# A change to a kernel

A Trainium2 kernel in raw Bass. Each change is traced through the code before it is run; then its result is given, and at the end why.

## The inputs

From the reference program:

~~~python
D_MODEL = 1024
BATCH = 1
SEQ = 256
DEPTH = 2
CTX_LEN = 256
GRID_W = 64
ROPE_BASE = 10000.0
NORM_EPS = 1e-6
LN_EPS = 1e-5
NEG_INF = -1e30
N_MOD = 9
FFN_RES = 0.5
D_FF = 2816
A_HEADS = 8
A_KV_HEADS = 2
A_HEAD_DIM = 64
A_WINDOW = 128
A_BLOCK = 128
B_CH = 512
B_KERNEL = 31
A_Q_W = A_HEADS * A_HEAD_DIM
A_KV_W = A_KV_HEADS * A_HEAD_DIM
AB_IN_W = A_Q_W + 2 * A_KV_W + 2 * B_CH
AB_OUT_W = A_Q_W + B_CH
C_HEADS = 8
C_Q_LORA = 256
C_KV_LORA = 256
C_NOPE = 128
C_ROPE = 64
C_V = 128
C_BLOCK = 128
kernel_name = "hybrid_prefix_dit_macaron_block"
_drawn_inputs = setup_inputs
def setup_inputs(seed: int = 0) -> dict:
    key = jax.random.key(seed)
    ks = jax.random.split(key, 32)
    f32 = jnp.float32
    n_even = (DEPTH + 1) // 2
    n_odd = DEPTH // 2
    def w(k, shape, fan_in, gain=1.0):
        return jax.random.normal(k, shape, f32) * (gain * fan_in ** -0.5)
    def ones_noise(k, shape):
        return 1.0 + 0.02 * jax.random.normal(k, shape, f32)
    def small(k, shape):
        return 0.02 * jax.random.normal(k, shape, f32)
    return {
        "x": jax.random.normal(ks[0], (BATCH, SEQ, D_MODEL), f32),
        "c": jax.random.normal(ks[1], (BATCH, D_MODEL), f32),
        "ctx": jax.random.normal(ks[2], (BATCH, CTX_LEN, D_MODEL), f32),
        "c_ctx": jax.random.normal(ks[3], (D_MODEL,), f32),
        "w_mod": w(ks[4], (DEPTH, D_MODEL, N_MOD * D_MODEL), D_MODEL, 0.5),
        "b_mod": small(ks[5], (DEPTH, N_MOD * D_MODEL)),
        "g_norm": ones_noise(ks[6], (DEPTH, 3, D_MODEL)),
        "ffn_w_in": w(ks[7], (DEPTH, 2, D_MODEL, 2 * D_FF), D_MODEL),
        "ffn_w_out": w(ks[8], (DEPTH, 2, D_FF, D_MODEL), D_FF),
        "ab_w_in": w(ks[9], (n_even, D_MODEL, AB_IN_W), D_MODEL),
        "a_sink": 0.5 * jax.random.normal(ks[10], (n_even, A_HEADS), f32),
        "b_w_dw": w(ks[11], (n_even, B_KERNEL, B_CH), B_KERNEL),
        "b_b_dw": small(ks[12], (n_even, B_CH)),
        "b_ln_g": ones_noise(ks[13], (n_even, B_CH)),
        "b_ln_b": small(ks[14], (n_even, B_CH)),
        "ab_w_out": w(ks[15], (n_even, AB_OUT_W, D_MODEL), AB_OUT_W),
        "c_w_dq": w(ks[16], (n_odd, D_MODEL, C_Q_LORA), D_MODEL),
        "c_g_q": ones_noise(ks[17], (n_odd, C_Q_LORA)),
        "c_w_uq": w(ks[18], (n_odd, C_Q_LORA, C_HEADS * (C_NOPE + C_ROPE)), C_Q_LORA),
        "c_w_dkv": w(ks[19], (n_odd, D_MODEL, C_KV_LORA + C_ROPE), D_MODEL),
        "c_g_kv": ones_noise(ks[20], (n_odd, C_KV_LORA)),
        "c_w_uk": w(ks[21], (n_odd, C_KV_LORA, C_HEADS * C_NOPE), C_KV_LORA),
        "c_w_uv": w(ks[22], (n_odd, C_KV_LORA, C_HEADS * C_V), C_KV_LORA),
        "c_w_o": w(ks[23], (n_odd, C_HEADS * C_V, D_MODEL), C_HEADS * C_V),
        "g_final": ones_noise(ks[24], (D_MODEL,)),
    }
def setup_inputs(seed=0):
    import zlib
    import numpy as np
    out = dict(_drawn_inputs(seed))
    spreads = {}
    factors = {'b_mod': 2.697,
     'g_norm': 8.0,
     'a_sink': 8.0,
     'b_b_dw': 28.725,
     'b_ln_g': 37.213,
     'b_ln_b': 41.964,
     'c_g_q': 8.0,
     'c_g_kv': 22.354,
     'g_final': 23.341}
    for name, (base, spread) in spreads.items():
        noise = np.random.default_rng([zlib.crc32(name.encode()), seed]).standard_normal(out[name].shape)
        drawn = base * np.exp(spread * noise) if base else spread * noise
        out[name] = __import__('jax').numpy.asarray(drawn.astype(out[name].dtype))
    for name, factor in factors.items():
        out[name] = (out[name] * factor).astype(out[name].dtype)
    return out
~~~

## The kernel

This version passes the check below. Parts that the changes do not touch are left out, as marked.

~~~python
from contextlib import ExitStack
import numpy as np
import concourse.bass as bass
from concourse import mybir
P = 128
D = 1024
DT = D // P
LAT, CTX = 256, 256
TOK = LAT + CTX
D_FF = 2816
GROUPS = (8, 8, 6)
SLAB = 2048
HALF = SLAB // 2
HEADS = 8
A_DIM, A_KV, B_CH, TAPS = 64, 2, 512, 31
CT = B_CH // P
PAD = TAPS // 2
NOPE, ROPE, C_V, LORA = 128, 64, 128, 256
N_MOD = 9
MODT = N_MOD * DT
GRID_W = 64
NORM_EPS, LN_EPS = 1e-6, 1e-5
NEG = -1e30
# ... lines 24 to 30 stand in the diff
N_SLABS = W_FFN3 + FFN_SLABS
FFN_W = (W_FFN0, W_FFN1, W_FFN2, W_FFN3)
FFN_STEPS = sum(GROUPS)
FFN_OUTS = 4 * len(GROUPS)
B_FFN = (0, FFN_OUTS + 4, 2 * FFN_OUTS + 4, 3 * FFN_OUTS + 8)
B_AB = FFN_OUTS
B_MLA = 3 * FFN_OUTS + 4
MOD_FIRST = 2 * DT
MOD_STEPS = FFN_SLABS - 4
MOD_PHASES = ((0, 1, 2, 3, 4), (0, 1, 2, 3, 4), (1,), ())
# ... lines 41 to 56 left out
V_G, V_BMOD, V_GF = 0, 48, 48 + 2 * MODT
V_BDW = V_GF + DT
# ... lines 59 to 63 left out
V_WDW = V_SINK + HEADS
N_VEC = V_WDW + CT * TAPS
C_ID, C_MASK, C_COS, C_SIN = 0, P, 3 * P, 3 * P + LAT
# ... lines 67 to 69 left out
def build(nc, tokens, cond, cond_cols, vecs, consts, wmod, wstream, out):
# ... lines 71 to 73 left out
    with ExitStack() as ctx:
        def sb(name, shape, dt=F32, where=ctx):
            return where.enter_context(nc.sbuf_tensor(name, shape, dt))
        def sem(name):
            return ctx.enter_context(nc.semaphore(name))
        xT = sb("xT", [P, DT, TOK])
        a_hi = sb("a_hi", [P, DT, TOK], F32R)
        a_lo = sb("a_lo", [P, DT, TOK], F32R)
        h_hi = sb("h_hi", [P, 8, TOK], F32R)
        h_lo = sb("h_lo", [P, 8, TOK], F32R)
        raw = sb("raw", [P, 2, SLAB])
        w_hi = sb("w_hi", [P, 2, SLAB], F32R)
        w_lo = sb("w_lo", [P, 2, SLAB], F32R)
# ... lines 87 to 99 left out
        rdiag = sb("rdiag", [P, 2, P])
# ... lines 101 to 104 left out
        vec = sb("vec", [P, N_VEC])
# ... lines 106 to 111 left out
        scale = sb("scale", [P, 6, 2, DT])
# ... lines 113 to 117 left out
        den = sb("den", [P, 32])
        esink = sb("esink", [P, 32])
        rinv = sb("rinv", [P, 32])
        rv = sb("rv", [P, 4])
        ri = sb("ri", [P, 4], I32)
# ... lines 123 to 128 stand in the diff
        with ExitStack() as first:
            mring = sb("mring", [P, 4, D], where=first)
            cb = sb("cb", [P, 2, D], where=first)
            unread = sb("unread", [P, D], mybir.dt.bfloat16, where=first)
# ... lines 133 to 139 stand in the diff
        l_lo = sb("l_lo", [P, 3, TOK], F32R)
        conv = spare[:].rearrange("p (c n) -> p c n", c=CT)
        ident = cst[:, C_ID:C_ID + P]
# ... lines 143 to 150 left out
        AB_PT = [(x[:, 0], x[:, 1]) for x in (ab_pt_hi, ab_pt_lo)]
# ... lines 152 to 154 left out
        ps = [ctx.enter_context(nc.psum_tensor(f"ps{i}", [P, 512], F32)) for i in range(8)]
        OUTB = 4
        S_BANK, PT_BANK, O_BANK, NORM_BANK = (1, 4, 5), (6, 7), (0, 3), 6
        AB_S_BANK, AB_O_BANK, LN_BANK = (0, 1), 2, 3
        GLU_BANKS = ((4, 5), (6, 7), (4, 5), (4, 5))
# ... lines 160 to 166 left out
        raw_loaded = [sem(f"raw_loaded{i}") for i in range(2)]
        hi_ready = sem("hi_ready")
        lo_ready = sem("lo_ready")
        slab_done = sem("slab_done")
# ... lines 171 to 192 left out
        hhi_ready = sem("hhi_ready")
# ... lines 194 to 201 stand in the diff
        tap_add = sem("tap_add")
        step_done = sem("step_done")
        turned_done = sem("turned_done")
        rinv_ready = sem("rinv_ready")
        spread_done = sem("spread_done")
        spread_copy = sem("spread_copy")
        o_scaled = sem("o_scaled")
# ... lines 209 to 211 left out
        piece_lo = sem("piece_lo")
# ... lines 213 to 230 left out
        lat_copy = sem("lat_copy")
# ... lines 232 to 252 stand in the diff
            return slice(v * LAT, (v + 1) * LAT)
        def one_part(hi, lo, i):
# ... lines 255 to 267 stand in the diff
                n_step += 1
                MLA_SIGNAL.append((step_done, n_step))
# ... lines 270 to 314 left out
        AB_UNITS = ab_units()
        MLA_UNITS = units([(h, ((qt, 0),)) for h in range(HEADS) for qt in range(2)])
        AB_PAIRS = len(AB_UNITS) // 2
# ... lines 318 to 326 stand in the diff
            n = TOK // len(qts)
# ... lines 328 to 405 left out
        def _(pool):
# ... lines 407 to 409 left out
            def split_lo(w, slot):
                pool.wait_ge(hi_ready, w + 1)
                pool.tensor_tensor(w_lo[:, slot], raw[:, slot], w_hi[:, slot].bitcast(F32),
                                   ALU.subtract).then_inc(lo_ready, 1)
            def add_taps(first, last):
                for n in range(first, last):
                    c, tap = add_tap(n)
                    if n == 0:
                        pool.wait_ge(tap_first, 1)
                    if n == TAPS - 1:
                        pool.wait_ge(tap_first, 2)
                    pool.wait_ge(tap_prod, n + 1)
                    if n >= 1:
                        pool.wait_ge(tap_add, n)
                    pool.tensor_tensor(conv[:, c], conv[:, c], tap_slot(n), ALU.add).then_inc(tap_add, 1)
            def out_low(p):
                n = P * len(AB_UNITS[2 * p][1])
                pool.wait_ge(ot_hi, p + 1)
# ... lines 428 to 437 stand in the diff
                    add_taps(at, at + ADDS_AT[i])
                    at += ADDS_AT[i]
                if i >= 8 and i % 2 == 0:
                    out_low((i - 8) // 2)
            pool.wait_ge(lo_ready, W_MLA + 2)
# ... lines 443 to 449 left out
        def _(act):
            def split_hi(w, slot, base, i=None):
                value = 16 * (base // 2 + 1)
                act.wait_ge(raw_loaded[slot], value if i is None else i * 16 + value)
                act.activation(w_hi[:, slot], raw[:, slot], ACT.Copy).then_inc(hi_ready, 1)
# ... lines 455 to 505 left out
            def ffn(s, nt, tail):
                w, f, b = FFN_W[s], s * FFN_STEPS, B_FFN[s]
                for g, size in enumerate(GROUPS):
# ... lines 509 to 522 stand in the diff
                        continue
                    with act.Fori(0, 3, 2) as i:
                        for j in range(2):
                            act.wait_ge(slab_done, i + (w + j + 1))
                            act.wait_ge(raw_loaded[(w + j) % 2], i * 8 + 16 * ((w + j + 2) // 2 + 1))
# ... lines 528 to 588 left out
            def tap_products(first, last):
                for n in range(first, last):
                    c, tap = add_tap(n)
                    if n >= 3:
                        act.wait_ge(tap_add, n - 2)
                    act.activation(tap_slot(n).rearrange("p (v n) -> p v n", v=2), ypad[:, c, :, tap:tap + LAT],
                                   ACT.Copy, scale=vec[:, V_WDW + c * TAPS + tap:V_WDW + c * TAPS + tap + 1]) \
                       .then_inc(tap_prod, 1)
            def first_product(c, tap, bias):
                act.wait_ge(glu_done, c + 1)
                dst, src = conv[:, c].rearrange("p (v n) -> p v n", v=2), ypad[:, c, :, tap:tap + LAT]
                col = vec[:, V_WDW + c * TAPS + tap:V_WDW + c * TAPS + tap + 1]
                if bias:
                    act.activation(dst, src, ACT.Identity, bias=vec[:, V_BDW + c:V_BDW + c + 1],
                                   scale=col).then_inc(tap_first, 1)
# ... lines 604 to 610 stand in the diff
            def ab_high(j):
                bank, tile, (s, value), turn = AB_PIECES[j]
                if turn:
                    act.wait_ge(turned_done, AB_TURN[j])
                else:
                    act.wait_ge(s, value)
                act.activation(h_hi[:, tile], ps[bank][:], ACT.Copy).then_inc(piece_hi, 1)
            act.wait_ge(slab_done, w + 1)
            act.activation(v_rows, ps[1][:], ACT.Copy).then_inc(v_copy, 1)
            split_hi(G0, G0 % 2, G0)
            ab_high(0)
            act.wait_ge(slab_done, w + 2)
            ab_high(1)
# ... lines 624 to 634 stand in the diff
                    n = P * len(units[2 * p][1])
                    r0 = spread_at(p)
                    act.wait_ge(spread_done, p + 1)
                    if p >= 2:
                        act.wait_ge(o_scaled, p - 1)
                    act.activation(rspread[:, p % 2, 0:n], ps[AB_O_BANK][:, r0:r0 + n], ACT.Copy).then_inc(spread_copy, 1)
                if i < len(units):
# ... lines 642 to 645 left out
                    for b, (_, _, c0, width) in enumerate(spans(qts)):
                        col = cols[b]
                        last = act.activation(probs[:, i % 3, c0:c0 + width], ps[AB_S_BANK[i % 2]][:, c0:c0 + width],
                                              ACT.Exp, bias=nmax[:, col:col + 1], scale=A_DIM ** -0.5,
                                              accum_out=den[:, col:col + 1])
                    last.then_inc(exp_done, 1)
# ... lines 652 to 657 stand in the diff
                    if e >= 4:
                        act.wait_ge(pv_done, e // 2 - 1)
                    act.activation(pt_unit(AB_PT[0], e, units[e][1]), pt_bank(e, units[e][1]),
                                   ACT.Copy).then_inc(pt_hi, 1)
                if i >= 7 and i % 2:
                    p = (i - 7) // 2
                    act.wait_ge(o_scaled, p + 1)
                    act.activation(ab_out(h_hi, p), onorm[:, p % 2, 0:P * len(units[2 * p][1])],
# ... lines 666 to 686 stand in the diff
                    at += ADDS_AT[i]
                if i in (LN_UNIT + 3, LN_UNIT + 4):
                    for c in (0, 1) if i == LN_UNIT + 3 else (2, 3):
# ... lines 690 to 692 left out
                        act.activation(sq[:, c % 2], conv[:, c], ACT.Square).then_inc(stat_sq, 1)
            def ln_emit(k):
                for dst in (full[:, k % 2], a_hi[:, 4 + k]):
                    last = act.activation(dst, xn[:, k % 2], ACT.Silu, bias=vec[:, V_LNB + k:V_LNB + k + 1],
# ... lines 697 to 703 stand in the diff
            for i, nt in ((0, LAT), (1, TOK)):
                act.wait_ge(slab_done, w + i + 1)
                for t in range(2):
                    dst = latent_copies[:, 0, t * LAT:(t + 1) * LAT] if i == 0 else latent_copies[:, 1 + t]
                    act.activation(dst, ps[2 * i + t][:, 0:nt], ACT.Copy).then_inc(lat_copy, 1)
# ... lines 709 to 741 left out
        def _(dve):
# ... lines 743 to 747 left out
            def mod_dot(slot, value, n):
                dve.wait_ge(mod_loaded[slot], value)
                dve.wait_ge(mod_first, n + 1)
                dve.tensor_tensor_reduce(unread[:], mring[:, slot], cb[:, 0], 1.0, 0.0,
                                         ALU.mult, ALU.add, stage[:, 0, slot:slot + 1]).then_inc(mod_first, 1)
                dve.tensor_tensor_reduce(mring[:, slot], mring[:, slot], cb[:, 1], 1.0, 0.0, ALU.mult, ALU.add,
                                         stage[:, 1, slot:slot + 1]).then_inc(mod_dots, 1)
# ... lines 755 to 903 left out
            def split_lo(w, slot, i=None):
                dve.wait_ge(hi_ready, w + 1 if i is None else i + (w + 1))
                dve.tensor_tensor(w_lo[:, slot], raw[:, slot], w_hi[:, slot].bitcast(F32),
                                  ALU.subtract).then_inc(lo_ready, 1)
            def ffn(s, nt, tail, n0=0, finals=()):
# ... lines 909 to 913 left out
                dve.wait_ge(lo_ready, w + 2)
                phase = 0
                for g, size in enumerate(GROUPS):
# ... lines 917 to 934 stand in the diff
                        n0 += 2 * size
                    phase += 1
                    w, f = w + size, f + size
                    if g < len(finals) and finals[g]:
                        dve.wait_ge(mod_cols, n0)
# ... lines 940 to 986 left out
            def dve_taps(first, last):
                for n in range(first, last):
                    c, tap = dve_tap(n)
                    sums, whole = tap_view(ps[LN_BANK][:]), tap_view(conv[:, c])
                    if n:
                        dve.wait_ge(conv_op, n)
                    if c == 3 and tap == OWN_TAPS:
                        dve.wait_ge(tap_add, CONV_ADDS)
                        dve.tensor_tensor(whole, sums, whole, ALU.add).then_inc(conv_op, 1)
                        continue
# ... lines 997 to 1003 stand in the diff
                        ins = dve.scalar_tensor_tensor(out=whole if tap == TAPS - 1 else sums, in0=x, scalar=col,
                                                       in1=sums, op0=ALU.mult, op1=ALU.add)
                    ins.then_inc(conv_op, 1)
# ... lines 1007 to 1015 left out
            def ab_low(j):
                bank, tile, _, _ = AB_PIECES[j]
                dve.wait_ge(piece_hi, j + 1)
                dve.tensor_tensor(h_lo[:, tile], ps[bank][:], h_hi[:, tile].bitcast(F32),
# ... lines 1020 to 1025 stand in the diff
            def attention(units, u0, factor, pt_hi_buf, pt_lo_buf, out_to):
                for i in range(len(units) + 6):
                    if i < len(units):
                        h, qts, at = units[i]
# ... lines 1030 to 1106 left out
            ab_low(2)
# ... lines 1108 to 1115 stand in the diff
                if i < len(units):
                    h, qts, cols = units[i]
# ... lines 1118 to 1125 left out
                if i == 0:
# ... lines 1127 to 1137 stand in the diff
                    e = i - 3
                    qts = units[e][1]
# ... lines 1140 to 1147 stand in the diff
                if i >= 2 and i % 2 == 0 and (i - 2) // 2 < AB_PAIRS:
                    p = (i - 2) // 2
                    b = pair_cols(p)
# ... lines 1151 to 1161 stand in the diff
                    dve.wait_ge(pv_done, p + 1)
# ... lines 1163 to 1169 left out
                    last.then_inc(o_scaled, 1)
                dve_taps(at, at + max(taps - 3, 0))
                at += max(taps - 3, 0)
# ... lines 1173 to 1178 stand in the diff
                if i in (LN_UNIT + 2, LN_UNIT + 3):
                    dve.wait_ge(ln_mean, 1)
                    for c in (0, 1) if i == LN_UNIT + 2 else (2, 3):
                        dve.scalar_tensor_tensor(out=conv[:, c], in0=ps[LN_BANK][:], scalar=-1.0 / B_CH,
                                                 in1=conv[:, c], op0=ALU.mult, op1=ALU.add).then_inc(ln_cent, 1)
# ... lines 1184 to 1190 left out
                    dve.tensor_tensor(ss[:, 0], ss[:, 0], ss[:, 1], ALU.add).then_inc(stat_add, 1)
# ... lines 1192 to 1199 stand in the diff
            dve.wait_ge(mod_cols, 2 * MODT)
# ... lines 1201 to 1227 left out
        def _(pe):
# ... lines 1229 to 1488 left out
            pe.wait_ge(act_const, 2)
# ... lines 1490 to 1521 stand in the diff
                    h, qts, _ = units[i]
                    if i == 0:
                        pe.wait_ge(piece_lo, 3)
# ... lines 1525 to 1529 left out
                    for qt, key0, c0, width in spans(qts):
                        parts = ab_chunks(h, qt, key0)
                        for n, (lhs, rhs) in enumerate(parts):
                            last = pe.matmul(bank[:, c0:c0 + width], lhs, rhs, start=n == 0, stop=n == len(parts) - 1,
                                             skip_group_check=True)
                        if qt < 2:
                            m0 = P * (1 - qt)
# ... lines 1537 to 1561 stand in the diff
                    pe.wait_ge(exp_done, e + 1)
                    if e == 0:
                        pe.wait_ge(glu_done, 2)
                    if e >= 2:
                        pe.wait_ge(pt_lo, e - 1)
                    for _, _, c0, width in spans(qts):
                        b = c0 // width
                        for k in range(width // P):
                            c = (k * len(qts) + b) * P
# ... lines 1571 to 1576 stand in the diff
                    n = len(qts) * P
# ... lines 1578 to 1600 left out
            def ab_operand(k, c):
# ... lines 1602 to 1608 stand in the diff
# ... lines 1609 to 1611 left out
            pe.wait_ge(lo_ready, w + 3)
# ... lines 1613 to 1691 left out
def _ffn_slabs(w_in, w_out):
    n = D_FF // P
    gate_up = _tiles(w_in, DT, P).reshape(2, n, P, HALF)
    w_out = _tiles(w_out, n, P)
    slabs, at = [], 0
    for size in GROUPS:
        slabs.append(gate_up[:, at:at + size].transpose(1, 2, 0, 3).reshape(size, P, SLAB))
        part = w_out[:, :, at:at + size].reshape(4, 2, P, size * P).transpose(0, 2, 1, 3).reshape(4, P, 2 * size * P)
        if part.shape[2] < SLAB:
            part = np.concatenate([part, np.zeros((4, P, SLAB - part.shape[2]), part.dtype)], axis=2)
        slabs.append(part)
        at += size
    return slabs
# ... lines 1705 to 1711 stand in the diff
                               ab_w_out[aq:]], axis=0)
# ... lines 1713 to 1720 stand in the diff
    kr = np.concatenate([c_w_dkv[:, LORA:], c_w_dkv[:, LORA:]], axis=1)
    kr = _tiles(kr, DT, P).reshape(P, HALF)
    mla = [_pairs(c_w_dq, DT), _pairs(c_w_dkv[:, :LORA], DT),
           np.concatenate([kr, uq[:, :HALF]], axis=1)[None], uq[:, HALF:][None],
# ... lines 1725 to 1731 stand in the diff
# ... lines 1732 to 1738 left out
    half = ROPE // 2
    inv = (np.float32(10000.0) ** (-np.arange(0, half, 2, dtype=np.float32) / np.float32(half))).astype(np.float32)
    row = (t // GRID_W).astype(np.float32)[:, None] * inv
    col = (t % GRID_W).astype(np.float32)[:, None] * inv
# ... lines 1743 to 1747 left out
    return np.ascontiguousarray(c, dtype=np.float32)
def kernel(x, c, ctx, c_ctx, w_mod, b_mod, g_norm, ffn_w_in, ffn_w_out, ab_w_in, a_sink, b_w_dw, b_b_dw,
# ... lines 1750 to 1753 left out
     ab_w_out, c_w_dq, c_g_q, c_w_uq, c_w_dkv, c_g_kv, c_w_uk, c_w_uv, c_w_o, g_final) = (
        np.asarray(a) for a in (x, c, ctx, c_ctx, w_mod, b_mod, g_norm, ffn_w_in, ffn_w_out, ab_w_in, a_sink, b_w_dw,
                                b_b_dw, b_ln_g, b_ln_b, ab_w_out, c_w_dq, c_g_q, c_w_uq, c_w_dkv, c_g_kv, c_w_uk,
                                c_w_uv, c_w_o, g_final))
    tokens = np.concatenate([x[0], ctx[0]], axis=0).T.reshape(DT, P, TOK).transpose(1, 0, 2)
    taps = b_w_dw[0].reshape(TAPS, CT, P).transpose(2, 1, 0).reshape(P, CT * TAPS)
# ... lines 1760 to 1762 left out
    arrays = {
# ... lines 1764 to 1768 left out
# ... lines 1769 to 1779 stand in the diff
# ... lines 1780 to 1782 left out
~~~

## The check

Each version is built for the chip and then run in the instruction-level simulator with its race detector on. The run must end, and the outputs must be finite and agree with the reference within bounds. A version can fail by a data race, a semaphore race, a deadlock, NaN or inf, wrong values, a read of memory that it has not written, or a refusal by the build. The simulator fills memory that was never written with NaN and refuses most reads of bytes that still belong to an earlier tile.

## Change 1, to the kernel above

~~~diff
--- before.py
+++ after.py
@@ -24,7 +24,7 @@
 FFN_SLABS = sum(g + 4 for g in GROUPS)
 W_FFN0 = 0
 W_AB = W_FFN0 + FFN_SLABS
-W_FFN1 = W_AB + 7 + 4
+W_FFN1 = W_AB + 9 + 4
 W_FFN2 = W_FFN1 + FFN_SLABS
 W_MLA = W_FFN2 + FFN_SLABS
 W_FFN3 = W_MLA + 6 + 4
@@ -123,6 +123,8 @@
         ry = sb("ry", [P, 4])
         hv = sb("hv", [P, 4])
         rt = sb("rt", [P, 4])
+        y_hi = sb("y_hi", [P, 2, LAT + 2 * PAD], F32R)
+        y_lo = sb("y_lo", [P, 2, LAT + 2 * PAD], F32R)
         with ExitStack() as turned:
             ab_pt_hi = sb("ab_pt_hi", [P, 2, 2, TOK], F32R, where=turned)
             ab_pt_lo = sb("ab_pt_lo", [P, 2, 2, TOK], F32R, where=turned)
@@ -133,7 +135,6 @@
             ypad = sb("ypad", [P, CT, 2, LAT + 2 * PAD], where=first)
             rspread = sb("rspread", [P, 2, LAT], where=first)
             onorm = sb("onorm", [P, 2, LAT], where=first)
-            rwide = sb("rwide", [P, 2, P], where=first)
         q_hi = sb("q_hi", [P, 7, TOK], F32R)
         q_lo = sb("q_lo", [P, 7, TOK], F32R)
         l_hi = sb("l_hi", [P, 3, TOK], F32R)
@@ -194,8 +195,12 @@
         hid_ready = sem("hid_ready")
         tile0_done = sem("tile0_done")
         out_free = [sem(f"out_free{i}") for i in range(2)]
+        gate_done = sem("gate_done")
         glu_sig = sem("glu_sig")
         glu_done = sem("glu_done")
+        y_hi_ready = sem("y_hi_ready")
+        y_lo_ready = sem("y_lo_ready")
+        conv_copy = sem("conv_copy")
         conv_op = sem("conv_op")
         tap_first = sem("tap_first")
         tap_prod = sem("tap_prod")
@@ -232,21 +237,20 @@
         y_ready = sem("y_ready")
         kr_zeros = sem("kr_zeros")
         stored = sem("stored")
-        OWN_TAPS = 16
+        OWN_TAPS = 12
         CONV_ADDS = 2 * (TAPS - 1) - OWN_TAPS
-        DVE_TAPS = 2 * TAPS + OWN_TAPS + 1
-        G0, G1, G2, Q23, G3 = (W_AB + 2 + n for n in range(5))
+        DVE_TAPS = TAPS + OWN_TAPS + 1
+        G0, G1, G2, G3, CA, Q23, CB = (W_AB + 2 + n for n in range(7))
         GLU_SLAB = (G0, G1, G2, G3)
-        SLAB_AT = {0: G2, 5: Q23, 10: G3}
-        TAPS_FIRST = 9
-        TAPS_AT = (4, 4, 4, 4, 3, 3, 4, 4, 4, 3, 4, 4, 4, 4, 0, 4, 4, 4, 4, 1)
-        ADDS_AT = (0, 3, 3, 3, 0, 3, 3, 3, 3, 3, 3, 3, 0, 0, 0, 3, 3, 3, 3, 2)
-        assert TAPS_FIRST + sum(TAPS_AT) == DVE_TAPS and sum(ADDS_AT) == CONV_ADDS
-        POOL_SLABS = {4: G3, 9: W_AB + 7, 14: W_AB + 8}
+        TAPS_AT = (2, 4, 4, 4, 3, 4, 4, 4, 2, 2, 3, 1, 3, 3, 0, 0, 0, 0, 1)
+        ADDS_FIRST = 10
+        ADDS_AT = (3, 3, 3, 3, 1, 3, 3, 1, 0, 3, 3, 3, 3, 2, 2, 2)
+        assert sum(TAPS_AT) == DVE_TAPS and ADDS_FIRST + sum(ADDS_AT) == CONV_ADDS
+        POOL_SLABS = {4: CA, 8: Q23, 14: CB, 16: W_AB + 9, 20: W_AB + 10}
         def dve_tap(n):
-            return (0, n) if n < TAPS else (2, n - TAPS) if n < 2 * TAPS else (3, n - 2 * TAPS)
+            return (1, n) if n < TAPS else (3, n - TAPS)
         def add_tap(n):
-            return (1, n + 1) if n < TAPS - 1 else (3, n - (TAPS - 1) + OWN_TAPS + 1)
+            return (0, n + 1) if n < TAPS - 1 else (3, n - (TAPS - 1) + OWN_TAPS + 1)
         def tap_slot(n):
             return (ss[:, 0], ss[:, 1], tap_buf[:])[n % 3]
         def half(v):
@@ -255,13 +259,13 @@
             return [(slice(0, P), hi[:, i])], [(slice(0, P), hi[:, i], lo[:, i])]
         AB_PIECES = [(0, 4, (slab_done, W_AB + 1), True), (1, 5, (step_done, 1), False)]
         AB_PIECES += [(2 + t, t, (slab_done, W_AB + 2), True) for t in range(2)]
-        AB_PIECES += [(2 + t, t, (slab_done, Q23 + 1), True) for t in range(2, 4)]
+        AB_PIECES += [(4, 2, (step_done, 2), True), (4, 3, (slab_done, Q23 + 1), True)]
         N_AB = len(AB_PIECES)
         AB_TURN = (1, None, 2, 3, 4, 5)
         MLA_STEPS = [[("kr", 0)], [("q", 0), ("q", 1)], [("q", 2), ("q", 3)], [("q", 4), ("q", 5)]]
         MLA_STEPS += [[("kn", 2 * i), ("kn", 2 * i + 1)] for i in range(4)]
         MLA_STEPS += [[("v", 2 * i), ("v", 2 * i + 1)] for i in range(4)]
-        MLA_SIGNAL, n_step = [], 1
+        MLA_SIGNAL, n_step = [], 2
         for i in range(len(MLA_STEPS)):
             ends = {1: W_MLA + 3, 3: W_MLA + 4, 7: W_MLA + 5, 11: W_MLA + 6}.get(i)
             if ends is None:
@@ -318,9 +322,6 @@
         LN_UNIT = 20
         def spread_at(p):
             return 2 * P if len(AB_UNITS[2 * p][1]) == 1 else 0
-        def rinv_wide(p):
-            buf = (rdiag, rwide)[p % 2]
-            return buf[:, 0:len(AB_UNITS[2 * p][1])].rearrange("p b (u n) -> p b u n", u=2)
         def pair_cols(p):
             return slice(AB_UNITS[2 * p][2][0], AB_UNITS[2 * p + 1][2][-1] + 1)
         def spans(qts):
@@ -428,10 +429,15 @@
                 pool.tensor_tensor(ab_out(h_lo, p), onorm[:, p % 2, 0:n], ab_out(h_hi, p).bitcast(F32),
                                    ALU.subtract).then_inc(ot_lo, 1)
             pool.wait_ge(lo_ready, W_AB + 2)
-            for w in (G0, G1, G2, Q23):
+            for w in (G0, G1, G2):
                 split_lo(w, w % 2)
-            at = 0
+            add_taps(0, ADDS_FIRST)
+            split_lo(G3, G3 % 2)
+            at = ADDS_FIRST
             for i in range(len(AB_UNITS) + 7):
+                if i == 5:
+                    pool.wait_ge(y_hi_ready, 1)
+                    pool.tensor_tensor(y_lo[:], ypad[:, 2], y_hi[:].bitcast(F32), ALU.subtract).then_inc(y_lo_ready, 1)
                 if i in POOL_SLABS:
                     split_lo(POOL_SLABS[i], POOL_SLABS[i] % 2)
                 if i < len(ADDS_AT):
@@ -509,14 +515,14 @@
                     with act.Fori(0, size - 1, 2) as i:
                         for j in range(2):
                             act.wait_ge(slab_done, i + (w + j + 1))
-                            act.wait_ge(raw_loaded[(w + j) % 2], i * 8 + 16 * ((w + j + 2) // 2 + 1))
-                            act.activation(w_hi[:, (w + j) % 2], raw[:, (w + j) % 2],
-                                           ACT.Copy).then_inc(hi_ready, 1)
                             act.activation(sil[:, (f + j) % 2, 0:nt], ps[2 * ((f + j) % 2)][:, 0:nt],
                                            ACT.Silu).then_inc(sil_ready, 1)
                             act.wait_ge(pair_free, i + (f + j + 3))
                             act.activation(h_hi[:, ds(i + j, 1), 0:nt].rearrange("p a n -> p (a n)"),
                                            prod[:, (f + j) % 2, 0:nt], ACT.Copy).then_inc(hhi_ready, 1)
+                            act.wait_ge(raw_loaded[(w + j) % 2], i * 8 + 16 * ((w + j + 2) // 2 + 1))
+                            act.activation(w_hi[:, (w + j) % 2], raw[:, (w + j) % 2],
+                                           ACT.Copy).then_inc(hi_ready, 1)
                     w, f = w + size, f + size
                     if g == len(GROUPS) - 1:
                         tail(w, b)
@@ -604,7 +610,7 @@
                 else:
                     act.activation(dst, src, ACT.Copy, scale=col).then_inc(tap_first, 1)
             def glu_tanh(c):
-                act.wait_ge(slab_done, GLU_SLAB[c] + 1)
+                act.wait_ge(gate_done, c + 1)
                 if c:
                     act.wait_ge(glu_done, c)
                 act.activation(tanh_half, ps[GLU_BANKS[c][1]][:], ACT.Tanh, scale=0.5).then_inc(glu_sig, 1)
@@ -624,11 +630,14 @@
             ab_high(2)
             split_hi(G1, G1 % 2, G1)
             ab_high(3)
+            glu_tanh(0)
             act.wait_ge(slab_done, G0 + 1)
             split_hi(G2, G2 % 2, G2)
-            glu_tanh(0)
+            first_product(0, 0, True)
+            tap_products(0, ADDS_FIRST)
+            glu_tanh(1)
             units = AB_UNITS
-            at = 0
+            at = ADDS_FIRST
             for i in range(len(units) + 6):
                 if i >= 5 and i % 2 and (i - 5) // 2 < AB_PAIRS:
                     p = (i - 5) // 2
@@ -652,6 +661,9 @@
                     sink_cols = slice(cols[0], cols[-1] + 1, 2)
                     act.activation(esink[:, sink_cols], nmax[:, sink_cols], ACT.Exp,
                                    bias=vec[:, V_SINK + h:V_SINK + h + 1]).then_inc(sink_done, 1)
+                if i == 8:
+                    act.wait_ge(slab_done, G3 + 1)
+                    split_hi(Q23, Q23 % 2, Q23)
                 if 2 <= i < len(units) + 2:
                     e = i - 2
                     act.wait_ge(pt_done, e + 1)
@@ -666,21 +678,33 @@
                                    ACT.Copy).then_inc(ot_hi, 1)
                 if i == 0:
                     act.wait_ge(slab_done, G1 + 1)
-                    split_hi(Q23, Q23 % 2, Q23)
-                    glu_tanh(1)
-                if i == 1:
-                    first_product(1, 0, True)
+                    split_hi(G3, G3 % 2, G3)
+                if i == 2:
+                    glu_tanh(2)
                 if i == 4:
-                    glu_tanh(2)
-                    split_hi(G3, G3 % 2, G3)
+                    act.wait_ge(slab_done, G2 + 1)
+                    split_hi(CA, CA % 2, CA)
+                if i == 6:
+                    glu_tanh(3)
+                if i == 5:
+                    act.wait_ge(glu_done, 3)
+                    act.activation(y_hi[:], ypad[:, 2], ACT.Copy).then_inc(y_hi_ready, 1)
+                if i == 11:
+                    act.wait_ge(step_done, 2)
+                    ab_high(4)
+                if i == 14:
+                    act.wait_ge(slab_done, CA + 1)
+                    split_hi(CB, CB % 2, CB)
+                if i == 16:
+                    act.wait_ge(slab_done, Q23 + 1)
+                    split_hi(W_AB + 9, (W_AB + 9) % 2, W_AB + 9)
+                    ab_high(5)
+                if i == 20:
+                    act.wait_ge(slab_done, CB + 1)
+                    act.activation(conv[:, 2], ps[5][:], ACT.Identity, bias=vec[:, V_BDW + 2:V_BDW + 3],
+                                   scale=0.5).then_inc(conv_copy, 1)
+                    split_hi(W_AB + 10, (W_AB + 10) % 2, W_AB + 10)
                 if i == 9:
-                    act.wait_ge(slab_done, Q23 + 1)
-                    split_hi(W_AB + 7, (W_AB + 7) % 2, W_AB + 7)
-                    ab_high(4)
-                    ab_high(5)
-                if i == 14:
-                    glu_tanh(3)
-                    split_hi(W_AB + 8, (W_AB + 8) % 2, W_AB + 8)
                     first_product(3, OWN_TAPS, False)
                 if i < len(ADDS_AT):
                     tap_products(at, at + ADDS_AT[i])
@@ -697,7 +721,7 @@
                                           scale=vec[:, V_LNG + k:V_LNG + k + 1])
                 last.then_inc(nhi_ready, 1)
             norm_apply("ln", CT, ln_emit)
-            both_tail("ffn1", W_AB + 7, B_AB)
+            both_tail("ffn1", W_AB + 9, B_AB)
             ffn(1, TOK, lambda w, b: both_tail("ffn2", w, b))
             ffn(2, TOK, lambda w, b: both_tail("mla", w, b))
             w = W_MLA
@@ -917,18 +941,18 @@
                     with dve.Fori(0, size - 1, 2) as i:
                         for j in range(2):
                             slot = (f + j) % 2
-                            if phase in mods:
-                                mod_dot(2 * j, i * 8 + 16 * (n0 // 4 + 1), i * 2 + (n0 + 2 * j))
-                            split_lo(w + j + 2, (w + j) % 2, i)
                             dve.wait_ge(sil_ready, i + (f + j + 1))
                             dve.tensor_tensor(prod[:, slot, 0:nt], sil[:, slot, 0:nt], ps[2 * slot + 1][:, 0:nt],
                                               ALU.mult).then_inc(pair_free, 1)
                             if phase in mods:
-                                mod_dot(2 * j + 1, i * 8 + 16 * (n0 // 4 + 1), i * 2 + (n0 + 2 * j + 1))
+                                mod_dot(2 * j, i * 8 + 16 * (n0 // 4 + 1), i * 2 + (n0 + 2 * j))
                             dve.wait_ge(hhi_ready, i + (f + j + 1))
                             hi = h_hi[:, ds(i + j, 1), 0:nt].rearrange("p a n -> p (a n)").bitcast(F32)
                             lo = h_lo[:, ds(i + j, 1), 0:nt].rearrange("p a n -> p (a n)")
                             dve.tensor_tensor(lo, prod[:, slot, 0:nt], hi, ALU.subtract).then_inc(hid_ready, 1)
+                            split_lo(w + j + 2, (w + j) % 2, i)
+                            if phase in mods:
+                                mod_dot(2 * j + 1, i * 8 + 16 * (n0 // 4 + 1), i * 2 + (n0 + 2 * j + 1))
                         if phase in mods:
                             mod_store(i * 2 + n0, i * 2 + (n0 + 4))
                     if phase in mods:
@@ -997,7 +1021,7 @@
                     x, col = ypad[:, c, :, tap:tap + LAT], vec[:, V_WDW + c * TAPS + tap:V_WDW + c * TAPS + tap + 1]
                     if tap == 0:
                         dve.wait_ge(glu_done, c + 1)
-                        if c == 0:
+                        if c == 1:
                             dve.wait_ge(piece_lo, 4)
                         ins = dve.tensor_scalar(sums, x, col, vec[:, V_BDW + c:V_BDW + c + 1], ALU.mult, ALU.add)
                     else:
@@ -1020,6 +1044,7 @@
                                   ALU.subtract).then_inc(piece_lo, 1)
             def glu(c):
                 dve.wait_ge(glu_sig, c + 1)
+                dve.wait_ge(slab_done, GLU_SLAB[c] + 1)
                 dve.scalar_tensor_tensor(out=ypad[:, c, :, PAD:PAD + LAT], in0=tap_view(tanh_half), scalar=1.0,
                                          in1=tap_view(ps[GLU_BANKS[c][0]][:]), op0=ALU.add,
                                          op1=ALU.mult).then_inc(glu_done, 1)
@@ -1108,8 +1133,7 @@
             ab_turn(3)
             glu(0)
             ab_low(3)
-            at = TAPS_FIRST
-            dve_taps(0, at)
+            at = 0
             units = AB_UNITS
             for i in range(len(units) + 5):
                 taps = TAPS_AT[i] if i < len(TAPS_AT) else 0
@@ -1127,11 +1151,12 @@
                     glu(1)
                 if i == 4:
                     glu(2)
-                if i == 9:
+                if i == 8:
+                    glu(3)
+                if i == 11:
                     ab_turn(4)
+                if i == 16:
                     ab_turn(5)
-                if i == 14:
-                    glu(3)
                 dve_taps(at, at + min(taps, 1))
                 at += min(taps, 1)
                 if 3 <= i < len(units) + 3:
@@ -1140,8 +1165,9 @@
                     dve.wait_ge(pt_hi, e + 1)
                     dve.tensor_tensor(pt_unit(AB_PT[1], e, qts), pt_bank(e, qts),
                                       pt_unit(AB_PT[0], e, qts).bitcast(F32), ALU.subtract).then_inc(pt_lo, 1)
-                if i == 9:
+                if i == 11:
                     ab_low(4)
+                if i == 16:
                     ab_low(5)
                 dve_taps(at, at + max(min(taps - 1, 2), 0))
                 at += max(min(taps - 1, 2), 0)
@@ -1151,11 +1177,7 @@
                     dve.wait_ge(exp_done, 2 * p + 2)
                     dve.wait_ge(sink_done, 2 * p + 2)
                     link(dve.tensor_tensor(den[:, b], den[:, b], esink[:, b], ALU.add))
-                    if p >= 2:
-                        dve.wait_ge(spread_done, p - 1)
-                    dve.reciprocal(rinv_wide(p).rearrange("p b u n -> p (b u) n"),
-                                   den[:, b].unsqueeze(2).to_broadcast([P, 2 * len(units[2 * p][1]), A_DIM])) \
-                       .then_inc(rinv_ready, 1)
+                    dve.reciprocal(rinv[:, b], den[:, b]).then_inc(rinv_ready, 1)
                 if i >= 6 and i % 2 == 0:
                     p = (i - 6) // 2
                     n = P * len(units[2 * p][1])
@@ -1173,6 +1195,7 @@
                 if i == LN_UNIT:
                     dve.wait_ge(conv_op, DVE_TAPS)
                     dve.wait_ge(tap_add, CONV_ADDS)
+                    dve.wait_ge(conv_copy, 1)
                     link(dve.tensor_tensor(ss[:, 0], conv[:, 0], conv[:, 1], ALU.add))
                     link(dve.tensor_tensor(ss[:, 1], conv[:, 2], conv[:, 3], ALU.add))
                     dve.tensor_tensor(ss[:, 0], ss[:, 0], ss[:, 1], ALU.add).then_inc(ln_sum, 1)
@@ -1192,8 +1215,8 @@
                 if i == LN_UNIT + 6:
                     rsqrt(CALL["ln"], ps[LN_BANK][:, 0:4], 0, 1.0 / B_CH, LN_EPS)
             norm_apply("ln", LN_BANK, CT, TOK, lambda k: conv[:, k], lambda k: a_hi[:, 4 + k], lambda k: a_lo[:, 4 + k])
-            dve.wait_ge(lo_ready, W_AB + 9)
-            both_tail(1, "ffn1", W_AB + 7, B_AB)
+            dve.wait_ge(lo_ready, W_AB + 11)
+            both_tail(1, "ffn1", W_AB + 9, B_AB)
             n0 = ffn(1, TOK, lambda s, w, b: both_tail(s, "ffn2", w, b), n0, ((), (1, 0), (1, 1)))
             n0 = ffn(2, TOK, lambda s, w, b: both_tail(s, "mla", w, b), n0)
             assert n0 == 2 * MODT
@@ -1490,32 +1513,82 @@
             ffn(0, "ffn0", TOK, ffn_tail("ab"))
             w = W_AB
             head("ab", w)
-            def slab_products(slab, banks, first, last):
-                order = [(part, t, k) for part in ((0, 1), (2,)) for t in range(2) for k in range(DT)]
-                order = [(p, t, k) for part, t, k in order for p in part]
-                for n in range(first, last):
-                    part, t, k = order[n]
-                    if n == 0:
+            def slab_products(c, first, last):
+                slab = GLU_SLAB[c]
+                order = [(t, part, k) for t in (1, 0) for part in range(3) for k in range(DT)]
+                for t, part, k in order[first:last]:
+                    if (part, k) == (0, 0):
                         pe.wait_ge(hi_ready, slab + 1)
-                    if n == 4 * DT:
+                        if c >= 2:
+                            pe.wait_ge(glu_sig if t else glu_done, c if c == 3 else 1)
+                    if (part, k) == (2, 0):
                         pe.wait_ge(lo_ready, slab + 1)
                     lhs, rhs = (w_lo if part == 2 else w_hi), (a_lo if part == 1 else a_hi)
                     c0 = t * HALF + k * P
-                    ins = pe.matmul(ps[banks[t]][:], lhs[:, slab % 2, c0:c0 + P], rhs[:, k], start=part == 0 and k == 0,
+                    ins = pe.matmul(ps[GLU_BANKS[c][t]][:], lhs[:, slab % 2, c0:c0 + P], rhs[:, k],
+                                    start=part == 0 and k == 0, stop=part == 2 and k == DT - 1,
+                                    skip_group_check=True)
+                    if (part, k) == (2, DT - 1):
+                        ins.then_inc(gate_done if t else slab_done, 1)
+            def query_products(t, first, last):
+                order = [(part, k) for part in (0, 1, 2) for k in range(DT)]
+                for part, k in order[first:last]:
+                    if (part, k) == (0, 0) and t == 0:
+                        pe.wait_ge(hi_ready, Q23 + 1)
+                    if (part, k) == (2, 0) and t == 0:
+                        pe.wait_ge(lo_ready, Q23 + 1)
+                    lhs, rhs = (w_lo if part == 2 else w_hi), (a_lo if part == 1 else a_hi)
+                    c0 = t * HALF + k * P
+                    ins = pe.matmul(ps[4][:], lhs[:, Q23 % 2, c0:c0 + P], rhs[:, k], start=part == 0 and k == 0,
                                     stop=part == 2 and k == DT - 1, skip_group_check=True)
-                    if n == 6 * DT - 1:
+                    if (part, k) == (2, DT - 1):
+                        ins.then_inc(slab_done if t else step_done, 1)
+            def conv_products(slab, tap0, tap1, first, last):
+                order = [(part, tap) for part in (0, 1, 2) for tap in range(tap0, tap1)]
+                for part, tap in order[first:last]:
+                    if (part, tap) == (0, tap0):
+                        pe.wait_ge(hi_ready, slab + 1)
+                    if (part, tap) == (2, tap0):
+                        pe.wait_ge(lo_ready, slab + 1)
+                    lhs, rhs = (w_lo if part == 2 else w_hi), (y_lo if part == 1 else y_hi)
+                    c0 = (tap - tap0) * P
+                    ins = pe.matmul(ps[5][:].rearrange("p (v n) -> p v n", v=2), lhs[:, slab % 2, c0:c0 + P],
+                                    rhs[:, :, tap:tap + LAT], start=part == 0 and tap == 0,
+                                    stop=part == 2 and tap == TAPS - 1, skip_group_check=True)
+                    if (part, tap) == (2, tap1 - 1):
                         ins.then_inc(slab_done, 1)
             pe.wait_ge(v_copy, 1)
             for kt in range(4):
                 last = pe.transpose(ps[1][:, kt * P:(kt + 1) * P], v_rows[:, kt * P:(kt + 1) * P], ident)
             last.then_inc(step_done, 1)
-            slab_products(G0, GLU_BANKS[0], 0, 6 * DT)
-            slab_products(G1, GLU_BANKS[1], 0, 6 * DT)
+            slab_products(0, 0, 6 * DT)
+            slab_products(1, 0, 6 * DT)
             def ab_chunks(h, qt, k0):
                 r = slice(A_DIM * (h // 4), A_DIM * (h // 4 + 1))
                 hi, lo = [x[r, h % 4, qt * P:(qt + 1) * P] for x in (h_hi, h_lo)]
                 k_hi, k_lo = h_hi[r, 4, k0:TOK], h_lo[r, 4, k0:TOK]
                 return [(lo, k_hi), (hi, k_lo), (hi, k_hi)]
+            def projections(n):
+                i, first = n // 2, 6 * (n % 2)
+                if i < 8:
+                    slab_products(2 + i // 4, 12 * (i % 4) + first, 12 * (i % 4) + first + 6)
+                elif i in (9, 10):
+                    if n == 18:
+                        pe.wait_ge(glu_done, 4)
+                    query_products(0, 12 * (i - 9) + first, 12 * (i - 9) + first + 6)
+                elif i < 14:
+                    if n == 16:
+                        pe.wait_ge(glu_sig, 4)
+                        pe.wait_ge(y_hi_ready, 1)
+                        pe.wait_ge(y_lo_ready, 1)
+                    at = 12 * max(i - 10, 0) + first
+                    conv_products(CA, 0, 16, at, at + 6)
+                elif i < 16:
+                    if n == 28:
+                        pe.wait_ge(piece_lo, 5)
+                    query_products(1, 12 * (i - 14) + first, 12 * (i - 14) + first + 6)
+                elif i < 20:
+                    conv_products(CB, 16, TAPS, 12 * (i - 16) + first, 12 * (i - 16) + first + 6)
             units = AB_UNITS
             for i in range(len(units) + 4):
                 if i < len(units):
@@ -1537,25 +1610,7 @@
                             last = pe.matmul(bank[:, m0:m0 + P], ident_r[:], mask_r[:, qt], start=False, stop=True,
                                              skip_group_check=True)
                     last.then_inc(scores_done, 1)
-                if i >= 5 and i % 2:
-                    p = (i - 5) // 2
-                    pe.wait_ge(rinv_ready, p + 1)
-                    if p >= 1:
-                        pe.wait_ge(o_scaled, p)
-                    cols = (rdiag, rwide)[p % 2]
-                    for b in range(len(units[2 * p][1])):
-                        c0 = spread_at(p) + b * P
-                        last = pe.matmul(ps[AB_O_BANK][:, c0:c0 + P], cols[:, b], ident, start=True, stop=True)
-                    last.then_inc(spread_done, 1)
-                for first, slab in SLAB_AT.items():
-                    if first <= i < first + 4:
-                        if i == 0:
-                            pe.wait_ge(glu_done, 1)
-                        if i == 5:
-                            pe.wait_ge(glu_done, 3)
-                        if i == 10:
-                            pe.wait_ge(piece_lo, N_AB)
-                        slab_products(slab, (4, 5), 12 * (i - first), 12 * (i - first + 1))
+                projections(2 * i)
                 if 2 <= i < len(units) + 2:
                     e = i - 2
                     qts = units[e][1]
@@ -1571,6 +1626,20 @@
                             last = pe.transpose(ps[PT_BANK[e % 2]][:, c:c + P],
                                                 probs[:, e % 3, c0 + k * P:c0 + (k + 1) * P], ident)
                     last.then_inc(pt_done, 1)
+                if i >= 5 and i % 2:
+                    p = (i - 5) // 2
+                    pe.wait_ge(rinv_ready, p + 1)
+                    if p >= 1:
+                        pe.wait_ge(o_scaled, p)
+                    for b in range(len(units[2 * p][1])):
+                        c0 = spread_at(p) + b * P
+                        for u in range(2):
+                            col = units[2 * p + u][2][b]
+                            last = pe.matmul(ps[AB_O_BANK][A_DIM * u:A_DIM * (u + 1), c0:c0 + P],
+                                             rinv[:, col:col + 1].to_broadcast([P, A_DIM]), ident,
+                                             start=True, stop=True, skip_group_check=True)
+                    last.then_inc(spread_done, 1)
+                projections(2 * i + 1)
                 if i >= 5 and i % 2:
                     p = (i - 5) // 2
                     qts = units[2 * p][1]
@@ -1602,7 +1671,7 @@
                 if k < LATE:
                     return h_hi[:, O_TILE[k], c], h_lo[:, O_TILE[k], c]
                 return a_hi[:, k, c], a_lo[:, k, c]
-            both_tail("ffn1", B_AB, W_AB + 7, DT, ab_operand, ab_inputs)
+            both_tail("ffn1", B_AB, W_AB + 9, DT, ab_operand, ab_inputs)
             ffn(1, "ffn1", TOK, ffn_tail("ffn2"))
             ffn(2, "ffn2", TOK, ffn_tail("mla"))
             w = W_MLA
@@ -1705,7 +1774,7 @@
 def _pairs(w, rows):
     t = _tiles(w, rows, P)
     return t.reshape(t.shape[0] // 2, 2, P, rows * P).transpose(0, 2, 1, 3).reshape(-1, P, 2 * rows * P)
-def _stream(ffn_w_in, ffn_w_out, ab_w_in, ab_w_out, c_w_dq, c_w_uq, c_w_dkv, c_w_uk, c_w_uv, c_w_o):
+def _stream(ffn_w_in, ffn_w_out, ab_w_in, w_dw, ab_w_out, c_w_dq, c_w_uq, c_w_dkv, c_w_uk, c_w_uv, c_w_o):
     aq, akv = HEADS * A_DIM, A_KV * A_DIM
     wq = ab_w_in[:, :aq].reshape(D, 2, 4, A_DIM).transpose(0, 2, 1, 3).reshape(D, aq)
     ab_w_out = np.concatenate([ab_w_out[:aq].reshape(2, 4, A_DIM, D).transpose(1, 0, 2, 3).reshape(aq, D),
@@ -1713,8 +1782,11 @@
     wa, wg = ab_w_in[:, aq + 2 * akv:aq + 2 * akv + B_CH], ab_w_in[:, aq + 2 * akv + B_CH:]
     wconv = np.concatenate([wa.reshape(D, CT, 1, P), wg.reshape(D, CT, 1, P)], axis=2).reshape(D, 2 * B_CH)
     half, glu = aq // 2, 2 * P
-    wab = np.concatenate([ab_w_in[:, aq:aq + 2 * akv], wq[:, :half], wconv[:, :3 * glu], wq[:, half:],
-                          wconv[:, 3 * glu:]], axis=1)
+    wab = np.concatenate([ab_w_in[:, aq:aq + 2 * akv], wq[:, :half], wconv], axis=1)
+    taps = np.zeros((P, 2 * SLAB), np.float32).reshape(P, 2 * SLAB // P, P)
+    taps[np.arange(P), :TAPS, np.arange(P)] = w_dw[:, 2 * P:3 * P].T
+    taps = taps.reshape(P, 2, SLAB).transpose(1, 0, 2)
+    ab = [_pairs(wab, DT), taps[:1], _pairs(wq[:, half:], DT), taps[1:], _pairs(ab_w_out, DT)]
     uq = c_w_uq.reshape(LORA, HEADS, NOPE + ROPE)
     uq = np.concatenate([uq[:, :, :NOPE].reshape(LORA, -1), uq[:, :, NOPE:].reshape(LORA, -1)], axis=1)
     uq = _tiles(uq, 2, P).transpose(1, 0, 2, 3).reshape(P, 3 * HALF)
@@ -1725,7 +1797,7 @@
            _tiles(c_w_uk, 2, P).transpose(1, 0, 2, 3).reshape(1, P, SLAB),
            c_w_uv.reshape(2, P, D).transpose(1, 0, 2).reshape(1, P, SLAB),
            _pairs(c_w_o, DT)]
-    slabs = (_ffn_slabs(ffn_w_in[0, 0], ffn_w_out[0, 0]) + [_pairs(wab, DT), _pairs(ab_w_out, DT)]
+    slabs = (_ffn_slabs(ffn_w_in[0, 0], ffn_w_out[0, 0]) + ab
              + _ffn_slabs(ffn_w_in[0, 1], ffn_w_out[0, 1]) + _ffn_slabs(ffn_w_in[1, 0], ffn_w_out[1, 0])
              + mla + _ffn_slabs(ffn_w_in[1, 1], ffn_w_out[1, 1]))
     return np.concatenate(slabs, axis=0)
@@ -1769,11 +1841,11 @@
         "wmod": np.concatenate([w_mod[0][:, :MOD_FIRST * P].reshape(2, 4, P, 2, DT, P).transpose(4, 0, 2, 1, 3, 5)
                                 .reshape(MOD_FIRST, P, D),
                                 w_mod.transpose(0, 2, 1).reshape(2 * MODT, P, D)[MOD_FIRST:]], axis=0),
-        "wstream": _stream(ffn_w_in, ffn_w_out, ab_w_in[0], ab_w_out[0], c_w_dq[0], c_w_uq[0], c_w_dkv[0], c_w_uk[0],
+        "wstream": _stream(ffn_w_in, ffn_w_out, ab_w_in[0], b_w_dw[0], ab_w_out[0], c_w_dq[0], c_w_uq[0], c_w_dkv[0], c_w_uk[0],
                            c_w_uv[0], c_w_o[0]),
     }
     arrays = {k: np.ascontiguousarray(a) for k, a in arrays.items()}
-    nc = bacc.Bacc("TRN2", target_bir_lowering=False, num_devices=1)
+    nc = bacc.Bacc("TRN2", target_bir_lowering=False, num_devices=1, dynamic_dma_scratch_size=8192)
     args = [nc.dram_tensor(k, a.shape, mybir.dt.from_np(a.dtype), kind="ExternalInput").ap()
             for k, a in arrays.items()]
     out = nc.dram_tensor("out", [P, DT, LAT], mybir.dt.float32, kind="ExternalOutput").ap()
~~~

### Trace

1. Diff, in order.
- The AB section grows to 9+4 slabs.
- `y_hi`/`y_lo` are added and `rwide` goes.
- New semaphores are `gate_done`, `y_hi_ready`, `y_lo_ready` and `conv_copy`.
- The tap schedule changes: DVE takes channel tile 1, ACT/Pool tile 0, PE tile 2 through slabs CA and CB, and tile 3 is shared.
- Piece 4 moves to `step_done` 2, piece 5 moves to bank 4, and `n_step` starts at 2.
- Pool gains the `y_lo` subtract. The FFN loops on ACT and DVE are reordered.
- `glu_tanh` waits on `gate_done`, and `glu` adds `slab_done`.
- The reciprocal now writes `rinv`. PE spreads it with broadcast weights, and the spread moves after the P transposes.
- `projections` carries slabs G2 to CB.
- The host stream gains tap diagonals, and the DMA scratch becomes 8192.

2. Slabs. `FFN_SLABS` = 18+16 − hence 22+12 = 34, so W_AB=34. G0..G3=36..39, CA=40, Q23=41, CB=42, outputs 43..46, W_FFN1=47. Slots are 0,1,0,1,0,1,0,1. The old W_FFN1 was 45, so its parity is kept. On the host, `_pairs(wab)` holds 256+256+1024 columns, which is 6 slabs. Then come `taps[:1]`, one query slab, `taps[1:]` and 4 output slabs, 13 in all, in the order of the constants.

3. Tap diagonals. `taps[np.arange(P), :TAPS, np.arange(P)]` has shape (128,31), as does `w_dw[:, 2P:3P].T`. CA holds taps 0..15, and CB holds 16..30 at `c0=(tap-tap0)*P`, at most 1920. `start` is true only at part 0, tap 0; `stop` only at part 2, tap 30. The conv copy has `scale=0.5`, while `glu` forms (tanh+1)*a, twice the gated value. The raw weights therefore need the half.

4. Counts. `TAPS_AT` sums to 17+14+12+1=44 = 31+12+1. Tile 1 ends at i=8 exactly (31), and tile 3 starts at i=9, after `glu(3)` at 8. `ADDS_FIRST` 10 + 20 through i=7 = 30, so n=30 (`TAPS-1`) comes at i=9, with `first_product(3, OWN_TAPS, False)` placed just before it. The total is 48 = 60−12, and i=15 is the last. The merge tap at i=18 waits `tap_add` 48.

5. `projections`. i=0..3 runs G2 (48 products, 12 per trip) and 4..7 runs G3. i=8 runs CA 0..11; 9 and 10 run the query t=0 (24); 11..13 run CA 12..47. 14 and 15 run the query t=1, and 16..19 run CB (45, the slice truncating 48). `slab_done` thus rises G2, G3, CA, Q23, CB, in number order. `step_done` 2 comes at i=10, and the MLA signals start at 3.

6. Does PE overwrite bank 5 or 4 too early? G2 t=1 waits `glu_sig` 1, t=0 `glu_done` 1. G3 waits `glu_sig` 3 and `glu_done` 3. CA into bank 5 waits `glu_sig` 4; the query into bank 4 waits `glu_done` 4. Query t=1 waits `piece_lo` 5, that is, `ab_low(4)` complete. Each last reader is covered, by bank.

7. Could the prologue lock? ACT does `glu_tanh(0)` (needs `gate_done` 1), then `slab_done` G0+1 and split G2, then `first_product(0)`, which needs `glu(0)`. DVE gets there after `ab_turn(3)`, needing no later ACT work. `tap_products(0,10)` needs Pool adds. Pool has passed `split_lo` for G0..G2, whose highs ACT issued already. Pool then waits for the G3 high, which ACT issues at i=0 after `slab_done` G1+1. That split comes before ACT's n=10 product, so nothing circles.

8. Middle trips.
- i=4: ACT splits CA after `slab_done` G2+1 (PE trip 3).
- i=5: ACT writes `y_hi` after `glu_done` 3 (DVE trip 4), and Pool writes `y_lo` before its adds of that trip. ACT's products come after `y_hi`.
- i=6: `glu_tanh(3)` needs `gate_done` 4, from PE n=11.
- i=8: ACT and DVE need G3's `slab_done`, from PE n=15.
- i=9: PE needs `glu_done` 4 and the high of Q23, both of trip 8.
- i=11: DVE `ab_turn(4)` needs `step_done` 2. ACT `ab_high(4)` needs only that turn, and DVE's `pt_lo` between turn and low needs an ACT trip 10 result.
- i=14: CA done at PE 13.
- i=16: Q23 done at PE 15.
- i=20: CB done at PE 19.
Every wait points to an earlier point of the other engine.

9. The spread now follows the transposes. ACT at i=5 begins with `spread_done` 1. PE must first transpose e=3, needing `exp_done` 4 (ACT trip 3) and `pt_lo` 2 (DVE trip 4). At i=11, e=9 needs `exp_done` 10 and `pt_lo` 8, also met. The removed wait on `spread_done` guarded the two-slot reciprocal buffer. `rinv[:, b]` has separate columns for each pair, so reuse is gone. Outputs at partitions 0 and 64 are separate quadrants, so each `start` clears only its own.

10. Slots: CB into 0 waits `slab_done` CA+1, slab 43 into 1 waits Q23+1, and slab 44 into 0 waits CB+1. Pool lows follow `hi_ready`. DVE's closing wait W_AB+11 counts two output slabs, 43 and 44.

11. Is conv tile 2 visible to the norm? ACT increments `conv_copy` at i=20, and DVE waits on it at `LN_UNIT`=20 before the sum. Its score maximum for that trip is earlier in its code, so ACT can get there. `ypad[:, 2]` is read whole; the pad fill is in left-out lines. The old taps read the same pads.

12. FFN reorder. ACT: silu, wait `pair_free`, high, then weight split w+j+2. DVE: product, `mod_dot`, wait `hhi_ready`, low, then `split_lo`. PE's next slab was split one step earlier, so there is no cycle. `prod` reuse stays behind `hhi_ready` and `sil` reuse behind `pair_free`. The two `mod_dot` calls keep their numbering.

13. Which line orders unit reads of query tiles 2 and 3? The removed PE wait `piece_lo, N_AB` at i=10 covered both. The visible new one is only `piece_lo` 5 at i=14. If heads run tile by tile with six units each, tile 2 is first read at i=12. Lines after `pe.wait_ge(piece_lo, 3)` are left out; a wait by head may stand there, so this stays open. DVE delivers piece 4 at 11 and piece 5 at 16, before trips 12 and 18.

14. Space. `y_hi`+`y_lo` add 2·2·286·4 = 4576 bytes per partition. The DMA scratch gives back 8192 if the default equals the 16 KiB carve-out that the Trainium skill's SBUF page states. The total cannot be formed.

15. Weighing. No printed line gives a certain failure. The riskiest new access is PE's CA write into bank 5, closed by `pe.wait_ge(glu_sig, 4)`. The residual risk is the query-tile wait in the left-out lines, a race or a lock if it is wrong. The forecast is a pass.

Verdict before the run: it passes the check (chance of passing: 76 in 100).

### Result

The version passed the check. It also gave the right result on a Trainium2 chip.

## Why change 1 passed

A near version failed with a data race:

~~~text
RaceCondition: Single-core race (core 0)
READ(ab_pt_hi) without proper synchronization with prior op WRITE(y_hi) which is Activation instruction #193, but this READ is only synchronized with Activation instructions through #188.
Prior Instruction I-1018 : ACT Activation wait:S[glu_done]>=3 out=[dt.float32r@y_hi_set:[[572, 128], [1, 572]]] in=[dt.float32@ypad_set+1144:[[2288, 128], [1, 572]], 0, 1, 0] func=ActivationFunctionType.Copy  update:S[y_hi_ready]++1
[cut]
~~~

From that version to this one (the hunks that bear on the fault; 10 others are left out):

~~~diff
--- before.py
+++ after.py
@@ -124,4 +124,6 @@
         hv = sb("hv", [P, 4])
         rt = sb("rt", [P, 4])
+        y_hi = sb("y_hi", [P, 2, LAT + 2 * PAD], F32R)
+        y_lo = sb("y_lo", [P, 2, LAT + 2 * PAD], F32R)
         with ExitStack() as turned:
             ab_pt_hi = sb("ab_pt_hi", [P, 2, 2, TOK], F32R, where=turned)
@@ -134,6 +136,4 @@
             rspread = sb("rspread", [P, 2, LAT], where=first)
             onorm = sb("onorm", [P, 2, LAT], where=first)
-        y_hi = sb("y_hi", [P, 2, LAT + 2 * PAD], F32R)
-        y_lo = sb("y_lo", [P, 2, LAT + 2 * PAD], F32R)
         q_hi = sb("q_hi", [P, 7, TOK], F32R)
         q_lo = sb("q_lo", [P, 7, TOK], F32R)
~~~

The riskiest place is where the new `y_hi` and `y_lo` live. Tensors made with `where=turned` or `where=first` give their bytes back when the block ends, and later tensors take them.

The near version allocated both after those blocks, just before `q_hi`. ACT's `act.activation(y_hi[:], ypad[:, 2], ACT.Copy)` at i=5 then fell on bytes of `ab_pt_hi`. That buffer is in use throughout the attention loop: ACT fills it with `pt_unit(AB_PT[0], ...)`, and later units read it. The message names exactly this pair of tensors: a read of `ab_pt_hi`, ordered only through Activation #188, against the `y_hi` write, #193. The reader is cut off; likely a DVE `pt_lo` subtract or a PE product.

No semaphore could mend this, since both contents are live: PE reads `y_hi` in CA and CB until i=19. The passing version allocates `y_hi` and `y_lo` before `with ExitStack() as turned:`, in the outer `ctx`, so they share nothing with either scoped group.

The deciding rule, that closed scopes free bytes for reuse, comes from the code's stacks and the allocation behaviour that the message confirms. Ten other hunks of the near diff are left out here; whether what they change would fail by itself cannot be told from this run.

The trace in hindsight. The forecast was right. Steps 5 to 8 carried it: the product counts, bank waits and trip order recount correctly. The decisive placement was never tested: step 1 lists `y_hi`/`y_lo` as added, and step 14 counts their 4576 bytes without asking which scope holds them or what shares their bytes. Step 13 rested on left-out lines and a guess of six units per tile; the pass shows that the query tiles are ordered, not by which line. Step 14's doubt about space is settled by the build. Step 11's pad fill, also in left-out lines, held.

To carry over. When a change adds an SBUF tensor among `ExitStack` scopes, compare its whole live range with every tensor of the scopes already closed above it, since semaphores for its own readers do not protect reused bytes.
